# A change to a kernel

A Trainium2 kernel in raw Bass. Each change is traced through the code before it is run; then its result is given, and at the end why.

## The inputs

From the reference program:

~~~python
D_MODEL = 1024
BATCH = 1
SEQ = 512
DEPTH = 1
HEAD_DIM = 64
NSA_HEADS = 8
NSA_KV_HEADS = 2
NSA_GROUP = NSA_HEADS // NSA_KV_HEADS
SB_HEADS = 8
CMP_LEN = 32
CMP_STRIDE = 16
CMP_HIDDEN = 256
SEL_LEN = 64
SEL_TOPK = 4
WINDOW = 512
Q_BLOCK = 128
N_BUCKETS = 32
MAX_DISTANCE = 128
D_FF = 4 * D_MODEL
EPS = 1e-6
NEG = -1e30
FORCE_BONUS = 1e4
NSA_Q_W = NSA_HEADS * HEAD_DIM
NSA_KV_W = NSA_KV_HEADS * HEAD_DIM
SB_W = SB_HEADS * HEAD_DIM
SPLITS = (NSA_Q_W, 6 * NSA_KV_W, 3 * NSA_HEADS, 3 * SB_W, 2 * D_MODEL)
IN_COLS = sum(SPLITS)
kernel_name = 'hybrid_nsa_stickbreaking_block'
_drawn_inputs = setup_inputs
def setup_inputs(seed: int = 0) -> dict:
    key = jax.random.key(seed)
    ks = jax.random.split(key, 20)
    def nrm(k, shape, scale):
        return jax.random.normal(k, shape, jnp.float32) * scale
    flat_in = CMP_LEN * HEAD_DIM
    return {
        'x': nrm(ks[0], (BATCH, SEQ, D_MODEL), 1.0),
        'norm_attn': 1.0 + nrm(ks[1], (DEPTH, D_MODEL), 0.1),
        'w_in': nrm(ks[2], (DEPTH, D_MODEL, IN_COLS), D_MODEL ** -0.5),
        'rel_bias': nrm(ks[3], (N_BUCKETS, NSA_HEADS), 0.5),
        'cmp_k_pe': nrm(ks[4], (DEPTH, CMP_LEN, HEAD_DIM), 0.1),
        'cmp_k_w1': nrm(ks[5], (DEPTH, flat_in, CMP_HIDDEN), flat_in ** -0.5),
        'cmp_k_b1': nrm(ks[6], (DEPTH, CMP_HIDDEN), 0.02),
        'cmp_k_w2': nrm(ks[7], (DEPTH, CMP_HIDDEN, HEAD_DIM), CMP_HIDDEN ** -0.5),
        'cmp_v_pe': nrm(ks[8], (DEPTH, CMP_LEN, HEAD_DIM), 0.1),
        'cmp_v_w1': nrm(ks[9], (DEPTH, flat_in, CMP_HIDDEN), flat_in ** -0.5),
        'cmp_v_b1': nrm(ks[10], (DEPTH, CMP_HIDDEN), 0.02),
        'cmp_v_w2': nrm(ks[11], (DEPTH, CMP_HIDDEN, HEAD_DIM), CMP_HIDDEN ** -0.5),
        'w_up_nsa': nrm(ks[12], (DEPTH, NSA_Q_W, D_MODEL), NSA_Q_W ** -0.5),
        'w_up_sb': nrm(ks[13], (DEPTH, SB_W, D_MODEL), SB_W ** -0.5),
        'w_out': nrm(ks[14], (DEPTH, D_MODEL, D_MODEL), D_MODEL ** -0.5),
        'norm_mlp': 1.0 + nrm(ks[15], (DEPTH, D_MODEL), 0.1),
        'w_ff1': nrm(ks[16], (DEPTH, D_MODEL, D_FF), D_MODEL ** -0.5),
        'w_ff2': nrm(ks[17], (DEPTH, D_FF, D_MODEL), D_FF ** -0.5),
        'norm_final': 1.0 + nrm(ks[18], (D_MODEL,), 0.1),
    }
def setup_inputs(seed=0):
    import zlib
    import numpy as np
    out = dict(_drawn_inputs(seed))
    spreads = {}
    factors = {'cmp_k_pe': 24.838, 'cmp_k_b1': 64.0, 'cmp_v_pe': 3.828, 'cmp_v_b1': 8.0}
    for name, (base, spread) in spreads.items():
        noise = np.random.default_rng([zlib.crc32(name.encode()), seed]).standard_normal(out[name].shape)
        drawn = base * np.exp(spread * noise) if base else spread * noise
        out[name] = __import__('jax').numpy.asarray(drawn.astype(out[name].dtype))
    for name, factor in factors.items():
        out[name] = (out[name] * factor).astype(out[name].dtype)
    return out
~~~

## The kernel

This version passes the check below. Parts that the changes do not touch are left out, as marked.

~~~python
import math
from contextlib import ExitStack
import numpy as np
import concourse.bass as bass
from concourse import mybir
F32 = mybir.dt.float32
F32R = mybir.dt.float32r
BF16 = mybir.dt.bfloat16
U32 = mybir.dt.uint32
ALU = mybir.AluOpType
ACT = mybir.ActivationFunctionType
AX = mybir.AxisListType
P = 128
T = 512
D = 1024
# ... lines 16 to 20 left out
HG = H // G
PAIRS = 4
# ... lines 23 to 30 left out
QF = 4
EPS = 1e-6
ALL = slice(0, P)
ALL_T = slice(0, T)
# ... lines 35 to 37 left out
FORCE = 1e4
P_CK, P_CV, P_V, P_KS, P_KW, P_QN = 0, 1, 2, 4, 5, 6
P_SV, P_SQK, P_GM = 10, 14, 22
P_UP = P_GM + 16
# ... lines 42 to 50 stand in the diff
GM_IN_ATT = 12
GM_SB = 4
# ... lines 53 to 57 left out
NS_PRODUCTS = [0, 0, 24 - NS_AHEAD] + [2, 4, 3, 4, 4, 4, 3, 4] * 7 + [2, 4, 3, 4, 4] + [8, 6, 4, 0, 0]
# ... lines 59 to 66 left out
def bank_plan():
    order = [(("pan", 0), 0), (("pan", 1), 1), (("v", 0), 2), (("v", 1), 3), ("rms", 6), ("vec0", 7), (("v", 2), 4),
# ... lines 69 to 84 left out
    order += [(("s", u), u % 3) for u in range(UNITS)]
    order += [(("t", u), 3 + u % 2) for u in range(UNITS)]
    order += [(("ons", p), 5) for p in range(PAIRS)]
    for n in range(KT):
# ... lines 89 to 97 stand in the diff
    seen, use = {}, {}
    for name, b in order:
        assert name not in use, name
        use[name] = (b, seen.get(b, 0))
# ... lines 102 to 105 left out
def panel_product(p):
    if P_V <= p < P_V + 2:
        return "v", RT - 1
    if P_SV <= p < P_SV + RING:
        return "pan", p - RING
    if p < P_GM:
        return "pan", p
    if p < P_UP:
        return "gm", p - P_GM
    if p < P_OUT:
        return "up1", p - P_UP
    if p < P_FF:
        return "out", p - P_OUT
    if p < P_FF2:
# ... lines 120 to 151 stand in the diff
def later_use(name, i):
    b, use = USE[name]
# ... lines 154 to 160 left out
def block_kernel(nc, xT, panels, w_gn, norms, rel_bias, pe, w1, b1, w2, onehot, cst, outT):
    with ExitStack() as ctx:
# ... lines 163 to 165 left out
        def place(name, shape, dt=F32, at=None):
            size = int(np.prod(shape[1:])) * (2 if dt == BF16 else 4)
            size += (-size) % 64
            start = top[0] if at is None else at
            if at is None:
                top[0] += size
            assert start + size <= limit, (name, start + size - limit)
            return nc.alloc_sbuf_tensor_at(name, shape, dt, offset=start)
        def sem(name):
            return ctx.enter_context(nc.semaphore(name))
        whi = place("whi", [P, RING, 8, P], F32R)
        at_wlo = top[0]
        wlo = place("wlo", [P, RING, 8, P], F32R)
        wraw = [place(f"wraw{i}", [P, 8, P], at=at_wlo + 4096 * i) for i in range(RING)]
        rstd_b = place("rstd_b", [P, T])
        tmp_at = top[0]
        tmp = place("tmp", [P, 2, T])
# ... lines 183 to 198 left out
        at_sbv = top[0]
# ... lines 200 to 306 left out
        h2 = place("h2", [P, 2, KT, T], F32R, at=at_q)
        h2h, h2l = h2[:, 0], h2[:, 1]
        r_h = place("r_h", [P, 2 * 8, T], F32R, at=at_sbv)
        r_l = place("r_l", [P, 2 * 8, T], F32R, at=at_sbv + 32768)
        h2raw = place("h2raw", [P, KT, T], at=at_sbv + 49152)
        tt = place("tt", [P, 2, 4, 4, T // 2], F32R, at=after_kept)
        th, tl = tt[:, 0], tt[:, 1]
        sh = place("sh", [P, 4, 4, P], F32R, at=at_sbq + 4096)
        land = place("land", [P, 8, P], at=at_sbq + 12288)
# ... lines 316 to 331 stand in the diff
        full = [sem(f"bank{i}_full") for i in range(8)]
        free = [sem(f"bank{i}_free") for i in range(8)]
        def where(name):
            return name if isinstance(name, list) else USE[name]
        def claim(eng, name):
            b, n = where(name)
            if not (isinstance(n, int) and n == 0):
                eng.wait_ge(free[b], n)
            return bank[b]
        def filled(ins, name):
            ins.then_inc(full[where(name)[0]], 1)
        def result(eng, name):
            b, n = where(name)
            eng.wait_ge(full[b], n + 1)
            return bank[b]
        def emptied(ins, name):
            ins.then_inc(free[where(name)[0]], 1)
        def stored(eng, name):
            b, n = where(name)
            eng.wait_ge(free[b], n + 1)
# ... lines 352 to 355 left out
        w_in = [sem(f"panel_in{i}") for i in range(RING)]
        sv_in = [sem(f"stick_value_panel_in{c}") for c in range(RING)]
        w_hi, w_lo, w_used = sem("panel_hi"), sem("panel_lo"), sem("panel_low_half_used")
# ... lines 359 to 370 left out
        o_hi, qm_done = sem("mixer_out_hi"), sem("masked_queries")
        s_exp, s_rec, s_nrm, s_pv = sem("scores_exp"), sem("sum_reciprocal"), sem("probs_ready"), sem("sparse_pv")
        sig_done, mxs, m_hi, m_lo = sem("gates"), sem("mixed"), sem("mixed_hi"), sem("mixed_lo")
        x_sq, x_ss, h2hi, h2lo, rs2 = sem("x_squared"), sem("x_sqsum"), sem("h2_hi"), sem("h2_lo"), sem("rstd2_ready")
        r_sq, r_hi, r_lo = sem("relu_squared"), sem("r_hi"), sem("r_lo")
        raw_h2, hx_raw, hx_hi, hx_lo = sem("h2_raw"), sem("h2_sums"), sem("h2_sums_hi"), sem("h2_sums_lo")
        s_raw, s_hi, s_lo = sem("weight_sums"), sem("weight_sums_hi"), sem("weight_sums_lo")
        pa_hi, pa_lo, pd_hi, pd_lo = sem("pair_first_hi"), sem("pair_first_lo"), sem("pair_second_hi"), sem("pair_second_lo")
        s3_used, u2_ready, u2_copied, v_ready = sem("third_sum_used"), sem("u2_in_bank"), sem("u2_copied"), sem("v_in_bank")
# ... lines 380 to 401 stand in the diff
        def stick_pv_done(eng, h):
            result(eng, ("osb", h // 2))
        def sparse_pv_done(eng, run):
# ... lines 405 to 407 left out
            else:
                eng.wait_ge(s_pv, p + 1)
# ... lines 410 to 420 left out
        def _(sp):
            def panel(p, i=0):
                if p >= RING:
                    sp.wait_ge(w_used, p - RING + 1 + RING * i)
                sp.dma_start(wraw[p % RING][:], panels[p + RING * i].rearrange("p (k m) -> p k m", k=8)).then_inc(w_in[p % RING], 16)
            def panel_loop(first, last):
                rounds = (last - first) // RING
                with sp.Fori(0, rounds) as i:
                    for j in range(RING):
                        panel(first + j, i)
                for p in range(first + RING * rounds, last):
                    panel(p)
# ... lines 433 to 466 left out
            for p in range(P_SQK, P_SQK + RING):
                sp.wait_ge(w_used, p - 2 * RING + 1)
                sp.dma_start(wraw[p % RING][:], panels[p].rearrange("p (k m) -> p k m", k=8)).then_inc(w_in[p % RING], 16)
            panel_loop(P_SQK + RING, P_GM + GM_SB + 4)
            for q in range(PAIRS):
# ... lines 472 to 474 left out
                sp.dma_start(hank[:, q], bass.AP(vf.tensor, 3 * P + 2 * T * q, [[1, P], [HG * 2 * T, G], [1, T]])).then_inc(hank_in[q], 16)
            panel_loop(P_GM + GM_SB + 5, P_UP + RING)
            sparse_pv_done(sp, 4 * PAIRS - 1)
# ... lines 478 to 509 stand in the diff
            sp.wait_ge(out_sem, 16 * 2 * KT)
        @block.gpsimd
        def _(pool):
# ... lines 513 to 518 left out
            for got, done, half in ((first_hi, first_lo, slice(0, 4)), (w_hi, w_lo, slice(4, 8))):
                pool.wait_ge(got, 1)
                nc.gpsimd.tensor_tensor(wlo[:, 0, half], wraw[0][:, half], whi[:, 0, half].bitcast(F32), ALU.subtract).then_inc(done, 1)
            for p in range(RING, P_SV):
                low(p)
            for c in range(RING):
                pool.wait_ge(w_hi, P_SV + c + 1)
# ... lines 526 to 532 stand in the diff
            for p in range(P_SQK + RING * rounds, N_PLAIN):
                low(p)
        @block.scalar
        def _(act):
# ... lines 537 to 543 left out
            def split(p):
                s = slot(p)
                act.wait_ge(w_in[s], landed(p))
                if p >= RING:
                    result(act, in_slot_ahead_of(p))
                A(whi[:, s], wraw[s][:], ACT.Copy).then_inc(w_hi, 1)
# ... lines 550 to 712 left out
            exp_and_ln()
            for n in range(KT):
# ... lines 715 to 720 stand in the diff
                if n >= 2:
# ... lines 722 to 796 stand in the diff
                split(P_FF2 + 28 + n)
                stored(act, ("f2", 24 + n))
# ... lines 799 to 816 left out
        def _(dve):
# ... lines 818 to 1087 left out
            for n in range(KT):
# ... lines 1089 to 1098 left out
                V.tensor_tensor(a[:], a[:], b[:], ALU.add).then_inc(mxs, 1)
                dve.wait_ge(m_hi, n + 1)
                V.tensor_tensor(hl[:, n], a[:], hh[:, n].bitcast(F32), ALU.subtract).then_inc(m_lo, 1)
            dve.wait_ge(xres_in, 16 * RING)
            def add_sq(n, sq, acc, got, done):
                dve.wait_ge(got, n + 1)
                if n == 0:
                    V.tensor_copy(acc, sq).then_inc(done, 1)
# ... lines 1107 to 1112 stand in the diff
                emptied(ins, ("out", n))
                dve.wait_ge(h2hi, n + 1)
# ... lines 1115 to 1120 stand in the diff
            V.tensor_tensor(tr[:, T3], h2raw[:, 4:8, far], h2raw[:, 0:4, far], ALU.subtract).then_inc(hx_raw, 1)
            dve.wait_ge(x_ss_hi, 1)
            V.tensor_tensor(x_ss_r[:, 1], mx[0][:], x_ss_r[:, 0].bitcast(F32), ALU.subtract).then_inc(x_ss_lo, 1)
            dve.wait_ge(hx_raw, 1)
            V.tensor_tensor(tr[:, T2], h2raw[:, 4:8, far], tr[:, T1], ALU.subtract).then_inc(hx_raw, 1)
            dve.wait_ge(hx_raw, 3)
            V.tensor_tensor(tr[:, T4], h2raw[:, 4:8, near], tr[:, T2], ALU.subtract).then_inc(hx_raw, 1)
            for i in range(4):
                if i == 2:
# ... lines 1130 to 1135 stand in the diff
            def hidden_low(nr):
# ... lines 1137 to 1178 stand in the diff
                V.tensor_tensor(t, a[:, near], t, ALU.add).then_inc(c11_made, 1)
                dve.wait_ge(c11_made, 2 * j + 1)
                V.tensor_tensor(t, a[:, far], t, ALU.add).then_inc(c11_made, 1)
# ... lines 1182 to 1243 stand in the diff
                if j + 1 < N_SEVEN:
                    third_sum(j + 1)
                    pair_first_low(j + 1, 0)
                c22(j)
                if j + 1 < N_SEVEN:
# ... lines 1249 to 1255 stand in the diff
            hidden_low(8 * QF - 1)
            for n in range(4):
                add_product(("f2", 24 + n), n)
# ... lines 1259 to 1276 left out
        def _(pe_):
# ... lines 1278 to 1624 left out
            for n in range(2):
                panel(P_FF + n, ("ff", 0, n), h2h, h2l, 21, 24, tilewise=True)
            b = claim(pe_, "rms2")
            pe_.wait_ge(x_ss_lo, 1)
# ... lines 1629 to 1636 stand in the diff
                for k in range(4):
                    ins = M(o[:, 0:T // 2], wl[:, k], x[:, 0, k], start=False, stop=(stop and k == 3), skip_group_check=True)
                return ins
            def by_weight():
                return [(a, k) for a in range(3) for k in range(KT)]
            def last_rows_last():
                return [(a, k) for a in range(3) for k in range(6)] + [(a, k) for k in (6, 7) for a in (0, 2, 1)]
            def second_product(m, order, first=0, last=24):
                p, name = P_FF2 + m, ("f2", m)
                s, q = slot(p), m // 8
                b = bank[where(name)[0]]
                for i in range(first, last):
                    a, k = order[i]
                    if i == 0:
                        claim(pe_, name)
                        pe_.wait_ge(w_lo, p + 1)
                    if m % 8 == 0 and k >= 6:
                        if a == 1:
                            pe_.wait_ge(r_lo, 8 * q + k + 1)
                        else:
                            pe_.wait_ge(r_hi, 8 * q + k + 1)
                    elif i == 0 and m % 8 == 0:
                        pe_.wait_ge(r_lo, 8 * q + 6)
                    ins = M(b[:], (wlo if a == 0 else whi)[:, s, k, :], (r_l if a == 1 else r_h)[:, q % 2 * 8 + k], start=(i == 0), stop=(i == 23))
                    if a == 0 and k == KT - 1:
                        ins.then_inc(w_used, 1)
# ... lines 1663 to 1693 stand in the diff
            def total(t):
                b = claim(pe_, ("rms3", t))
# ... lines 1696 to 1729 left out
        add = np.where((n == own[:, None]) | (n == 0), FORCE, np.where(n <= own[:, None], 0.0, -FORCE))
# ... lines 1731 to 1734 left out
def kernel(**inputs):
# ... lines 1736 to 1738 left out
    w_in = a["w_in"][0]
    order = np.concatenate([np.arange(64) + 64 * h for j in range(PAIRS) for h in (j, j + HG)])
# ... lines 1741 to 1750 left out
    ff1 = cols(a["w_ff1"][0])
    ff2 = [cols(a["w_ff2"][0][D * q:D * q + D]) for q in range(QF)]
    parts = [cols(kvc(0)), cols(kvc(1)), cols(kvc(3)), cols(kvc(5)), cols(kvc(2)), cols(kvc(4)),
             cols(w_in[:, 0:512][:, order]), cols(sb[:, 1024:1536])]
    for p in range(PAIRS):
# ... lines 1756 to 1764 stand in the diff
    w_gn = w_in[:, 1280:1304].reshape(KT, P, 24).transpose(1, 0, 2)
    norms = np.stack([a["norm_attn"][0], a["norm_mlp"][0], a["norm_final"]]).reshape(3, KT, P).transpose(2, 0, 1)
# ... lines 1767 to 1777 left out
    args = [nc.dram_tensor(k, v.shape, mybir.dt.from_np(v.dtype), kind="ExternalInput").ap() for k, v in arrays.items()]
    args.append(nc.dram_tensor("out_0_dram", (P, KT, T), F32, kind="ExternalOutput").ap())
# ... lines 1780 to 1783 left out
~~~

## The check

Each version is built for the chip and then run in the instruction-level simulator with its race detector on. The run must end, and the outputs must be finite and agree with the reference within bounds. A version can fail by a data race, a semaphore race, a deadlock, NaN or inf, wrong values, a read of memory that it has not written, or a refusal by the build. The simulator fills memory that was never written with NaN and refuses most reads of bytes that still belong to an earlier tile. The race detector takes semaphore waits and drains, with what follows from them, as order. Queue order serves between TensorE's matmuls and transposes, except in the row-tile case below; on another engine it does not order a compute instruction's write after an earlier compute instruction's read, whatever the distance. It also counts as data races, when nothing orders them, two engines on one PSUM bank and 32-partition quadrant, reads included; two matmuls from different row tiles of one tiling mode into one bank and quadrant; and two Pool instructions in which different Q7 cores both read or both write the same 16 partitions, the cores being counted from each operand's start partition. A wait on an engine's compute instruction covers its earlier compute instructions. Most reads of SBUF or PSUM bytes last written under another tensor's name are refused, padding included.

## Change 1, to the kernel above

~~~diff
--- before.py
+++ after.py
@@ -42,9 +42,9 @@
 P_OUT = P_UP + 8
 P_FF = P_OUT + 8
 RING = 4
-P_FF2 = P_FF + 8
+P_FF2 = P_FF + 4
 N_PLAIN = P_FF2 + 32
-N_SEVEN = 4 * 3
+N_SEVEN = 2 + 4 * 3
 NPANEL = P_FF + 64
 X_EARLY = 6
 WARM = 9
@@ -89,9 +89,11 @@
         order += [(("up0", n), 2 * (n % 2)), (("up1", n), 2 * (n % 2) + 1)]
     order += [(("out", n), 4 + n % 2) for n in range(KT)]
     order += [("rms2", 6)]
-    order += [(("ff", 0, n), n % 4) for n in range(8)]
+    order += [(("ff", 0, n), (0, 1, 4, 5)[n]) for n in range(4)]
     for j in range(N_SEVEN):
-        order += [(("wa", j), j % 2), (("wx", j), 2), (("wr", j), 3), (("f2", 2 * j), 4), (("f2", 2 * j + 1), 5)]
+        order += [(("wa", j), j % 2), (("wx", j), 2), (("wr", j), 3)]
+        if j >= 2:
+            order += [(("f2", 2 * j - 4), 4), (("f2", 2 * j - 3), 5)]
     order += [(("f2", 24 + n), 4 + n % 2) for n in range(4)]
     order += [(("end", t, n), 4 * t + n) for t in range(2) for n in range(4)]
     order += [(("rms3", t), t) for t in range(2)]
@@ -120,32 +122,59 @@
         return "ff", 0, p - P_FF
     return "f2", p - P_FF2
 def slot(p):
+    if p < P_FF + 2:
+        return p % RING
     if p < P_FF2:
-        return p % RING
+        return 2 + p % 2
     m = p - P_FF2
-    return m % 2 if m < 2 * N_SEVEN else (2, 0, 1, 3)[m % 4]
+    return m % 2 if m < 24 else (2, 0, 1, 3)[m % 4]
 def source(p):
     if p < P_FF2:
         return p
     m = p - P_FF2
-    return P_FF2 + 4 * (m // 2) + 2 + m % 2 if m < 2 * N_SEVEN else P_FF2 + 2 * N_SEVEN + m
+    return P_FF + 8 + 4 * (m // 2) + 2 + m % 2 if m < 24 else P_FF + 32 + m
+def pair_source(j, o):
+    return P_FF + 4 + 2 * j + o if j < 2 else P_FF + 4 * j + o
+def pair_slot(j):
+    return 0 if j < 2 else 2
+def landings():
+    count = [13 * 16] * RING
+    got = {}
+    def land(name, s):
+        count[s] += 16
+        got[name] = count[s]
+    land(("pair", 0), 0)
+    land(P_FF + 2, 2)
+    land(P_FF + 3, 3)
+    land(("pair", 1), 0)
+    land(("pair", 2), 2)
+    for m in range(32):
+        if m % 2 == 0 and m < 22:
+            land(("pair", 3 + m // 2), 2)
+        land(P_FF2 + m, slot(P_FF2 + m))
+    return got
+LANDED = landings()
 def in_slot_ahead_of(p):
+    if p < P_FF + 2:
+        return panel_product(p - RING)
     if p < P_FF2:
-        return panel_product(p - RING)
+        return "ff", 0, p - P_FF - 2
     m = p - P_FF2
     if m < 2:
-        return "ff", 0, 6 + m
+        return (("wx", 1), ("wr", 1))[m]
     if m < 24:
         return "f2", m - 2
     return (("wx", N_SEVEN - 1), ("f2", 22), ("f2", 23), ("wr", N_SEVEN - 1))[m - 24] if m < 28 else ("f2", m - 4)
 def sum_slots():
-    s = [(0, 1, 2, 3)]
+    s = [(0, 1, 2, 3), (5, 6, 7, 8), (9, 10, 11, 12), (0, 1, 2, 3)]
     spare = 4
-    for j in range(1, N_SEVEN):
+    for j in range(4, N_SEVEN):
         s1, s2, s3, s4 = s[-1]
         s.append((spare, s3, s2, s1))
         spare = s4
     return s
+def sums_ahead(j):
+    return 4 * {1: 2, 2: 1}.get(j, j)
 S1, S2, S3, S4 = range(4)
 SUM_SLOTS = sum_slots()
 T1, T3, T2, T4 = range(4)
@@ -316,16 +345,25 @@
         sl = place("sl", [P, 4, 4, P], F32R, at=at_sbv + 65536)
         tr = place("tr", [P, 4, 4, T // 2], at=after_kept + 16384)
         sr = place("sr", [P, 4, 4, P], at=at_sbv + 65536)
+        more_sums = []
+        for g, at in enumerate((at_sbv + 16384, at_sbv + 49152)):
+            more_sums.append((place(f"sh{g}", [P, 4, 4, P], F32R, at=at), place(f"sl{g}", [P, 4, 4, P], F32R, at=at + 8192), place(f"sr{g}", [P, 4, 4, P], at=at + 8192)))
+        land2 = place("land2", [P, 8, P], at=at_sbv + 32768 + 12288)
+        tmp2 = place("tmp2", [P, 2, T], at=at_sbv + 74752)
+        def second_raw(j):
+            return land2 if j == 2 else land
+        def joined(j):
+            return tmp2 if j % 2 else tmp
         u2s = place("u2s", [P, T // 2], at=at_sbv + 73728)
         def sum_hi(j, i):
             c = SUM_SLOTS[j][i]
-            return sh[:, c] if c < 4 else whi[:, 3, 0:4]
+            return whi[:, 3, 0:4] if c == 4 else sh[:, c] if c < 4 else more_sums[(c - 5) // 4][0][:, (c - 5) % 4]
         def sum_raw(j, i):
             c = SUM_SLOTS[j][i]
-            return sr[:, c] if c < 4 else wraw[3][:, 0:4]
+            return wraw[3][:, 0:4] if c == 4 else sr[:, c] if c < 4 else more_sums[(c - 5) // 4][2][:, (c - 5) % 4]
         def sum_lo(j, i):
             c = SUM_SLOTS[j][i]
-            return sl[:, c] if c < 4 else wlo[:, 3, 0:4]
+            return wlo[:, 3, 0:4] if c == 4 else sl[:, c] if c < 4 else more_sums[(c - 5) // 4][1][:, (c - 5) % 4]
         fin_sq = place("fin_sq", [P, 2, T], at=after_kept)
         fin_ss = place("fin_ss", [P, T], at=after_kept + 4096)
         bank = [ctx.enter_context(nc.psum_tensor(f"bank{i}", [P, T], F32)) for i in range(8)]
@@ -380,22 +418,18 @@
         c11_made, c22_made, pos2 = sem("c11_parts_joined"), sem("c22_parts_joined"), sem("second_tile_relu")
         x_copied, c12_copied, u2_made, c21_made = sem("m2_high_copied"), sem("c12_high_copied"), sem("u2_made"), sem("c21_made")
         pos1 = sem("first_tile_relu")
+        land2_in = sem("pair_two_second_in")
         m7_copied, land_in = sem("m7_copied"), sem("pair_second_in")
         y_sq, y_ss, rs3, y_fin = sem("y_squared"), sem("y_sqsum"), sem("rstd3_ready"), sem("y_final")
         vf = nc.dram_tensor("bias_by_distance", [H, 2 * T], F32, kind="Internal").ap()
         def qm_steps(p):
             return 6 + (4 if p else 0) + 2 * p
         def landed(p):
-            if p < P_FF2:
+            if p < P_FF + 2:
                 return 16 * (p // RING + (1 if p < P_SV else 0))
-            m = p - P_FF2
-            if m < 2 * N_SEVEN:
-                return 16 * (source(p) // RING)
-            if slot(p) == 3:
-                return 16 * (P_FF2 // RING + (m - 24) // 4)
-            return 16 * ((P_FF2 + 4 * N_SEVEN + 4 * ((m - 24) // 4) + (0, 2, 3, 1)[m % 4]) // RING)
+            return LANDED[p]
         def landed_first(j):
-            return 16 * ((P_FF2 + 4 * j) // RING)
+            return LANDED["pair", j]
         def gate_tile(i):
             return gm[:, i, :] if i < GM_IN_ATT else gm2[:, i - GM_IN_ATT, :]
         SB_A = [(0, 0, T), (1, T, 2 * T), (2, 2 * T, SBW)]
@@ -478,32 +512,50 @@
             for n in range(RING):
                 sp.dma_start(x_res[:, 2 * n:2 * n + 2], xT[2 * n:2 * n + 2].rearrange("k p t -> p k t")).then_inc(xres_in, 16)
                 panel(P_UP + RING + n)
-            panel_loop(P_UP + 2 * RING, P_FF2)
-            def late_panel(p):
+            panel_loop(P_UP + 2 * RING, P_FF + 2)
+            def late_panel(p, used):
+                sp.wait_ge(w_used, used + 1)
                 sp.dma_start(wraw[slot(p)][:], panels[source(p)].rearrange("p (k m) -> p k m", k=8)).then_inc(w_in[slot(p)], 16)
-            def pair_panel(j, o, dst, landed):
-                sp.dma_start(dst[:], panels[P_FF2 + 4 * j + o].rearrange("p (k m) -> p k m", k=8)).then_inc(landed, 16)
-            for j in range(N_SEVEN):
-                if j == 0:
-                    sp.wait_ge(w_used, P_FF + 5)
-                else:
+            def pair_first(j):
+                s = pair_slot(j)
+                sp.dma_start(wraw[s][:], panels[pair_source(j, 0)].rearrange("p (k m) -> p k m", k=8)).then_inc(w_in[s], 16)
+            def pair_second(j):
+                sp.dma_start(second_raw(j)[:], panels[pair_source(j, 1)].rearrange("p (k m) -> p k m", k=8)).then_inc(land2_in if j == 2 else land_in, 16)
+            pair_second(0)
+            sp.wait_ge(w_used, P_OUT + 6 + 1)
+            pair_first(0)
+            late_panel(P_FF + 2, P_FF)
+            sp.wait_ge(pd_lo, 1)
+            pair_second(1)
+            late_panel(P_FF + 3, P_FF + 1)
+            pair_second(2)
+            sp.wait_ge(w_used, P_FF + 2 + 1)
+            pair_first(2)
+            result(sp, ("wx", 0))
+            pair_first(1)
+            result(sp, ("wx", 1))
+            late_panel(P_FF2, P_FF + 3)
+            result(sp, ("wx", 2))
+            pair_first(3)
+            sp.wait_ge(pd_lo, 2)
+            pair_second(3)
+            result(sp, ("wr", 1))
+            late_panel(P_FF2 + 1, P_FF + 3)
+            for j in range(3, N_SEVEN):
+                if j > 3:
                     result(sp, ("wx", j - 1))
-                pair_panel(j, 0, wraw[2], w_in[2])
-                if j:
+                    pair_first(j)
                     sp.wait_ge(pd_lo, j)
-                pair_panel(j, 1, land, land_in)
-                for o in range(2):
-                    sp.wait_ge(w_used, P_FF2 + 2 * j - 2 + o + 1)
-                    late_panel(P_FF2 + 2 * j + o)
+                    pair_second(j)
+                for m in (2 * j - 4, 2 * j - 3):
+                    late_panel(P_FF2 + m, P_FF2 + m - 2)
             for n in range(8):
-                m = 2 * N_SEVEN + n
+                m = 24 + n
                 if n == 0:
                     result(sp, ("wx", N_SEVEN - 1))
                 elif n == 3:
                     result(sp, ("wr", N_SEVEN - 1))
-                else:
-                    sp.wait_ge(w_used, P_FF2 + (m - 3 if n < 3 else m - 4) + 1)
-                late_panel(P_FF2 + m)
+                late_panel(P_FF2 + m, P_FF2 + (21, 22, 23, 23)[n] if n < 4 else P_FF2 + m - 4)
             for t in range(2):
                 for n in range(0, KT, t + 1):
                     output(sp, t, n)
@@ -526,7 +578,7 @@
                 for k in range(0, KT, 2):
                     ins = nc.gpsimd.tensor_tensor(svw_l[:, c, k:k + 2], svraw[c][:, k:k + 2], svw_h[:, c, k:k + 2].bitcast(F32), ALU.subtract)
                 ins.then_inc(w_lo, 1)
-            rounds = (P_FF2 - P_SQK) // RING
+            rounds = (P_FF + 2 - P_SQK) // RING
             with pool.Fori(0, rounds) as i:
                 for p in range(P_SQK, P_SQK + RING):
                     low(p, i)
@@ -715,6 +767,23 @@
                 act.wait_ge(mxs, n + 1)
                 A(hh[:, n], mx[2 * (n % 2)][:], ACT.Copy).then_inc(m_hi, 1)
                 split(P_UP + n + RING)
+            def pair_first_high(j):
+                slot_j = pair_slot(j)
+                act.wait_ge(w_in[slot_j], landed_first(j))
+                result(act, (("out", 6), ("wx", 0), ("ff", 0, 2))[j] if j < 3 else ("wx", j - 1))
+                A(whi[:, slot_j], wraw[slot_j][:], ACT.Copy).then_inc(pa_hi, 1)
+            def second_landed(eng, j):
+                if j == 2:
+                    eng.wait_ge(land2_in, 16)
+                else:
+                    eng.wait_ge(land_in, 16 * (j + 1 if j < 2 else j))
+            def pair_second_high(j):
+                second_landed(act, j)
+                result(act, (("out", 7), ("wr", 0), ("ff", 0, 3))[j] if j < 3 else ("wr", j - 1))
+                A(whi[:, pair_slot(j) + 1, 4:8], second_raw(j)[:, 4:8], ACT.Copy).then_inc(pd_hi, 1)
+            def sum_high(j, i):
+                act.wait_ge(s_raw, sums_ahead(j) + i + 1)
+                A(sum_hi(j, i), sum_raw(j, i), ACT.Copy).then_inc(s_hi, 1)
             for n in range(KT):
                 stored(act, ("out", n))
                 A(h2h[:, n], x_res[:, n], ACT.Copy, scale=nrm[:, 1, n:n + 1]).then_inc(h2hi, 1)
@@ -722,75 +791,107 @@
                     act.wait_ge(x_ss, n - 1)
                 A(tmp[:, n % 2], x_res[:, n], ACT.Square).then_inc(x_sq, 1)
                 A(h2raw[:, n], x_res[:, n], ACT.Copy, scale=nrm[:, 1, n:n + 1]).then_inc(raw_h2, 1)
-                split(P_OUT + n + RING)
+                if n < 6:
+                    split(P_OUT + n + RING)
+                if n == 6:
+                    pair_first_high(0)
+                    for i in range(4):
+                        sum_high(0, i)
             act.wait_ge(x_ss, KT)
             A(x_ss_r[:, 0], mx[0][:], ACT.Copy).then_inc(x_ss_hi, 1)
             for i in range(4):
+                if i == 2:
+                    split(P_FF + 2)
                 act.wait_ge(hx_raw, i + 1)
                 A(th[:, i], tr[:, i], ACT.Copy).then_inc(hx_hi, 1)
+            pair_second_high(0)
             ps = result(act, "rms2")
             emptied(A(rstd_b[:], ps[:], ACT.Ln, bias=epsc[:], scale=1.0 / D), "rms2")
             stored(act, "rms2")
             A(rstd_b[:], rstd_b[:], ACT.Exp, scale=-0.5).then_inc(rs2, 1)
             def hidden_high(nr):
                 q, n = divmod(nr, 8)
-                t = tmp[:, n % 2]
+                t = (tmp if nr < 4 else joined((nr - 4) // 2))[:, n % 2]
                 A(r_h[:, q % 2 * 8 + n], t, ACT.Square).then_inc(r_hi, 1)
                 A(t, t, ACT.Square).then_inc(r_sq, 1)
-            def pair_first_high(j):
-                act.wait_ge(w_in[2], landed_first(j))
-                result(act, ("wx", j - 1) if j else ("ff", 0, 4))
-                A(whi[:, 2], wraw[2][:], ACT.Copy).then_inc(pa_hi, 1)
-            def pair_second_high(j):
-                act.wait_ge(land_in, 16 * (j + 1))
-                result(act, ("wr", j - 1) if j else ("ff", 0, 5))
-                A(whi[:, 3, 4:8], land[:, 4:8], ACT.Copy).then_inc(pd_hi, 1)
-            def sum_high(j, i):
-                act.wait_ge(s_raw, 4 * j + i + 1)
-                A(sum_hi(j, i), sum_raw(j, i), ACT.Copy).then_inc(s_hi, 1)
-            for n in range(8):
-                if n < 4:
-                    split(P_FF + n + RING)
+            def plain_high(n):
                 stored(act, ("ff", 0, n))
                 hidden_high(n)
-                if n == 4:
-                    pair_first_high(0)
-                if n == 5:
-                    for i in range(4):
-                        sum_high(0, i)
-                if n >= 6:
-                    split(P_FF2 + n - 6)
+            def first_tile_high(j):
+                act.wait_ge(pos1, j + 1)
+                hidden_high(4 + 2 * j)
+            def second_tile_high(j):
+                act.wait_ge(pos2, j + 1)
+                hidden_high(5 + 2 * j)
+            def m2_high(j):
+                if j != 1:
+                    act.wait_ge(r_lo, 2 * j + 1 if j else 3)
+                A(joined(j)[:, 0, 0:T // 2], result(act, ("wx", j))[:, 0:T // 2], ACT.Copy).then_inc(x_copied, 1)
+            def m7_high(j):
+                act.wait_ge(s3_used, j + 1)
+                if j != 1:
+                    act.wait_ge(r_lo, 2 * j + 2 if j else 4)
+                A(joined(j)[:, 1, T // 2:T], bank[3][:, 0:T // 2], ACT.Copy).then_inc(m7_copied, 1)
+            def u2_high(j):
+                if j:
+                    stored(act, ("wr", j - 1))
+                act.wait_ge(u2_ready, j + 1)
+                A(u2s[:], bank[j % 2][:, 0:T // 2], ACT.Copy).then_inc(u2_copied, 1)
             def c12_high(j):
-                A(tmp[:, 0, T // 2:T], result(act, ("wa", j))[:, 0:T // 2], ACT.Copy).then_inc(c12_copied, 1)
-            for j in range(N_SEVEN):
-                if j:
-                    c12_high(j - 1)
-                    act.wait_ge(pos1, j)
-                    hidden_high(8 + 2 * j - 2)
+                A(joined(j)[:, 0, T // 2:T], result(act, ("wa", j))[:, 0:T // 2], ACT.Copy).then_inc(c12_copied, 1)
+            split(P_FF + 3)
+            plain_high(0)
+            plain_high(1)
+            pair_first_high(2)
+            plain_high(2)
+            m2_high(0)
+            for i in range(4):
+                sum_high(2, i)
+            plain_high(3)
+            m7_high(0)
+            pair_first_high(1)
+            u2_high(0)
+            for i in range(4):
+                sum_high(1, i)
+            pair_second_high(1)
+            pair_second_high(2)
+            c12_high(0)
+            m2_high(1)
+            first_tile_high(0)
+            m7_high(1)
+            second_tile_high(0)
+            u2_high(1)
+            split(P_FF2)
+            m2_high(2)
+            c12_high(1)
+            first_tile_high(1)
+            m7_high(2)
+            second_tile_high(1)
+            pair_first_high(3)
+            u2_high(2)
+            split(P_FF2 + 1)
+            for i in range(4):
+                sum_high(3, i)
+            split(P_FF2 + 2)
+            split(P_FF2 + 3)
+            for j in range(3, N_SEVEN):
+                c12_high(j - 1)
+                first_tile_high(j - 1)
                 pair_second_high(j)
-                if j:
-                    act.wait_ge(pos2, j)
-                    hidden_high(8 + 2 * j - 1)
-                    stored(act, ("wr", j - 1))
-                act.wait_ge(r_lo, 8 + 2 * j - 1)
-                A(tmp[:, 0, 0:T // 2], result(act, ("wx", j))[:, 0:T // 2], ACT.Copy).then_inc(x_copied, 1)
-                act.wait_ge(s3_used, j + 1)
-                act.wait_ge(r_lo, 8 + 2 * j)
-                A(tmp[:, 1, T // 2:T], bank[3][:, 0:T // 2], ACT.Copy).then_inc(m7_copied, 1)
+                second_tile_high(j - 1)
+                m2_high(j)
+                m7_high(j)
                 if j + 1 < N_SEVEN:
                     pair_first_high(j + 1)
-                act.wait_ge(u2_ready, j + 1)
-                A(u2s[:], bank[j % 2][:, 0:T // 2], ACT.Copy).then_inc(u2_copied, 1)
-                split(P_FF2 + 2 * j + 2)
+                u2_high(j)
+                split(P_FF2 + 2 * j - 2)
                 if j + 1 < N_SEVEN:
                     for i in range(4):
                         sum_high(j + 1, i)
-                split(P_FF2 + 2 * j + 3)
+                split(P_FF2 + 2 * j - 1)
             c12_high(N_SEVEN - 1)
-            act.wait_ge(pos1, N_SEVEN)
-            hidden_high(8 * QF - 2)
-            act.wait_ge(pos2, N_SEVEN)
-            hidden_high(8 * QF - 1)
+            first_tile_high(N_SEVEN - 1)
+            second_tile_high(N_SEVEN - 1)
             split(P_FF2 + 26)
             split(P_FF2 + 27)
             for n in range(4):
@@ -1107,6 +1208,41 @@
                 else:
                     dve.wait_ge(done, n)
                     V.tensor_tensor(acc, acc, sq, ALU.add).then_inc(done, 1)
+            def first_sums(j):
+                if j == 2:
+                    dve.wait_ge(land2_in, 16)
+                else:
+                    dve.wait_ge(land_in, 16 * (j + 1 if j < 2 else j))
+                second, first = second_raw(j), wraw[pair_slot(j)]
+                V.tensor_tensor(sum_raw(j, S1), second[:, 0:4], second[:, 4:8], ALU.add).then_inc(s_raw, 1)
+                dve.wait_ge(w_in[pair_slot(j)], landed_first(j))
+                if j >= 4:
+                    dve.wait_ge(s3_used, j)
+                dve.wait_ge(s_raw, sums_ahead(j) + 1)
+                V.tensor_tensor(sum_raw(j, S2), sum_raw(j, S1), first[:, 0:4], ALU.subtract).then_inc(s_raw, 1)
+            def third_sum(j):
+                if j >= 4:
+                    dve.wait_ge(u2_ready, j)
+                V.tensor_tensor(sum_raw(j, S3), wraw[pair_slot(j)][:, 0:4], second_raw(j)[:, 0:4], ALU.subtract).then_inc(s_raw, 1)
+            def fourth_sum(j):
+                if j >= 4:
+                    dve.wait_ge(v_ready, j)
+                dve.wait_ge(s_raw, sums_ahead(j) + 2)
+                V.tensor_tensor(sum_raw(j, S4), wraw[pair_slot(j)][:, 4:8], sum_raw(j, S2), ALU.subtract).then_inc(s_raw, 1)
+            def sum_low(j, i):
+                dve.wait_ge(s_raw, sums_ahead(j) + 4)
+                dve.wait_ge(s_hi, sums_ahead(j) + i + 1)
+                V.tensor_tensor(sum_lo(j, i), sum_raw(j, i), sum_hi(j, i).bitcast(F32), ALU.subtract).then_inc(s_lo, 1)
+            def pair_first_low(j, half):
+                dve.wait_ge(s_raw, sums_ahead(j) + 3 + half)
+                dve.wait_ge(pa_hi, 1 + {1: 2, 2: 1}.get(j, j))
+                k, c = slice(4 * half, 4 * half + 4), pair_slot(j)
+                V.tensor_tensor(wlo[:, c, k], wraw[c][:, k], whi[:, c, k].bitcast(F32), ALU.subtract).then_inc(pa_lo, 1)
+            def pair_second_low(j):
+                dve.wait_ge(s_raw, sums_ahead(j) + 3)
+                dve.wait_ge(pd_hi, j + 1)
+                c = pair_slot(j) + 1
+                V.tensor_tensor(wlo[:, c, 4:8], second_raw(j)[:, 4:8], whi[:, c, 4:8].bitcast(F32), ALU.subtract).then_inc(pd_lo, 1)
             for n in range(KT):
                 ps = result(dve, ("out", n))
                 ins = V.tensor_tensor(x_res[:, n], ps[:], x_res[:, n], ALU.add)
@@ -1115,6 +1251,13 @@
                 V.scalar_tensor_tensor(out=h2l[:, n], in0=x_res[:, n], scalar=nrm[:, 1, n:n + 1], in1=h2h[:, n].bitcast(F32),
                                        op0=ALU.mult, op1=ALU.subtract).then_inc(h2lo, 1)
                 add_sq(n, tmp[:, n % 2], mx[0][:], x_sq, x_ss)
+                if n == 6:
+                    first_sums(0)
+                    third_sum(0)
+                    fourth_sum(0)
+                    pair_first_low(0, 0)
+                    pair_first_low(0, 1)
+                    sum_low(0, S3)
             near, far = slice(0, T // 2), slice(T // 2, T)
             dve.wait_ge(raw_h2, KT)
             V.tensor_tensor(tr[:, T1], h2raw[:, 0:4, far], h2raw[:, 0:4, near], ALU.subtract).then_inc(hx_raw, 1)
@@ -1130,6 +1273,8 @@
                     dve.wait_ge(hx_raw, 4)
                 dve.wait_ge(hx_hi, i + 1)
                 V.tensor_tensor(tl[:, i], tr[:, i], th[:, i].bitcast(F32), ALU.subtract).then_inc(hx_lo, 1)
+            pair_second_low(0)
+            sum_low(0, S2)
             dve.wait_ge(rs2, 1)
             def positive(out, src, cols):
                 return V.scalar_tensor_tensor(out=out, in0=src, scalar=0.0, in1=rstd_b[:, cols], op0=ALU.max, op1=ALU.mult)
@@ -1137,42 +1282,13 @@
                 q, n = divmod(nr, 8)
                 row = q % 2 * 8 + n
                 dve.wait_ge(r_sq, nr + 1)
-                V.tensor_tensor(r_l[:, row], tmp[:, n % 2], r_h[:, row].bitcast(F32), ALU.subtract).then_inc(r_lo, 1)
+                t = (tmp if nr < 4 else joined((nr - 4) // 2))[:, n % 2]
+                V.tensor_tensor(r_l[:, row], t, r_h[:, row].bitcast(F32), ALU.subtract).then_inc(r_lo, 1)
             def add_product(name, n):
                 ps = result(dve, name)
                 emptied(V.tensor_tensor(x_res[:, n], ps[:], x_res[:, n], ALU.add), name)
-            def first_sums(j):
-                dve.wait_ge(land_in, 16 * (j + 1))
-                V.tensor_tensor(sum_raw(j, S1), land[:, 0:4], land[:, 4:8], ALU.add).then_inc(s_raw, 1)
-                dve.wait_ge(w_in[2], landed_first(j))
-                if j:
-                    dve.wait_ge(s3_used, j)
-                dve.wait_ge(s_raw, 4 * j + 1)
-                V.tensor_tensor(sum_raw(j, S2), sum_raw(j, S1), wraw[2][:, 0:4], ALU.subtract).then_inc(s_raw, 1)
-            def third_sum(j):
-                if j:
-                    dve.wait_ge(u2_ready, j)
-                V.tensor_tensor(sum_raw(j, S3), wraw[2][:, 0:4], land[:, 0:4], ALU.subtract).then_inc(s_raw, 1)
-            def fourth_sum(j):
-                if j:
-                    dve.wait_ge(v_ready, j)
-                dve.wait_ge(s_raw, 4 * j + 2)
-                V.tensor_tensor(sum_raw(j, S4), wraw[2][:, 4:8], sum_raw(j, S2), ALU.subtract).then_inc(s_raw, 1)
-            def sum_low(j, i):
-                dve.wait_ge(s_raw, 4 * j + 4)
-                dve.wait_ge(s_hi, 4 * j + i + 1)
-                V.tensor_tensor(sum_lo(j, i), sum_raw(j, i), sum_hi(j, i).bitcast(F32), ALU.subtract).then_inc(s_lo, 1)
-            def pair_first_low(j, half):
-                dve.wait_ge(s_raw, 4 * j + 3 + half)
-                dve.wait_ge(pa_hi, j + 1)
-                k = slice(4 * half, 4 * half + 4)
-                V.tensor_tensor(wlo[:, 2, k], wraw[2][:, k], whi[:, 2, k].bitcast(F32), ALU.subtract).then_inc(pa_lo, 1)
-            def pair_second_low(j):
-                dve.wait_ge(s_raw, 4 * j + 3)
-                dve.wait_ge(pd_hi, j + 1)
-                V.tensor_tensor(wlo[:, 3, 4:8], land[:, 4:8], whi[:, 3, 4:8].bitcast(F32), ALU.subtract).then_inc(pd_lo, 1)
             def c11(j):
-                a, x, t = bank[j % 2], bank[2], tmp[:, 0, near]
+                a, x, t = bank[j % 2], bank[2], joined(j)[:, 0, near]
                 dve.wait_ge(x_copied, j + 1)
                 emptied(V.tensor_tensor(t, x[:, far], t, ALU.add), ("wx", j))
                 stored(dve, ("wx", j))
@@ -1182,62 +1298,108 @@
                 dve.wait_ge(c11_made, 2 * j + 2)
                 positive(t, t, near)
             def m7_low(j):
-                t = tmp[:, 1, far]
+                t = joined(j)[:, 1, far]
                 dve.wait_ge(m7_copied, j + 1)
                 V.tensor_tensor(t, bank[3][:, far], t, ALU.add).then_inc(c22_made, 1)
             def u2(j):
                 dve.wait_ge(u2_copied, j + 1)
                 V.tensor_tensor(u2s[:], bank[j % 2][:, far], u2s[:], ALU.add).then_inc(u2_made, 1)
             def c22(j):
-                a, t = bank[j % 2], tmp[:, 1, far]
+                a, t = bank[j % 2], joined(j)[:, 1, far]
                 dve.wait_ge(v_ready, j + 1)
                 dve.wait_ge(c22_made, 3 * j + 1)
                 V.tensor_tensor(t, a[:, near], t, ALU.add).then_inc(c22_made, 1)
                 dve.wait_ge(c22_made, 3 * j + 2)
                 V.tensor_tensor(t, a[:, far], t, ALU.add).then_inc(c22_made, 1)
             def c12(j):
-                t = tmp[:, 0, far]
+                t = joined(j)[:, 0, far]
                 dve.wait_ge(c12_copied, j + 1)
                 emptied(V.tensor_tensor(t, bank[j % 2][:, far], t, ALU.add), ("wa", j))
                 stored(dve, ("wa", j))
                 positive(t, t, far).then_inc(pos1, 1)
             def c21(j):
-                r, t = result(dve, ("wr", j)), tmp[:, 1, near]
+                r, t = result(dve, ("wr", j)), joined(j)[:, 1, near]
                 dve.wait_ge(u2_made, j + 1)
                 V.tensor_tensor(t, r[:, near], u2s[:], ALU.add).then_inc(c21_made, 1)
                 dve.wait_ge(c21_made, j + 1)
                 emptied(V.tensor_tensor(t, r[:, far], t, ALU.add), ("wr", j))
                 stored(dve, ("wr", j))
                 dve.wait_ge(c22_made, 3 * j + 3)
-                positive(tmp[:, 1], tmp[:, 1], ALL_T).then_inc(pos2, 1)
-            for n in range(8):
+                positive(joined(j)[:, 1], joined(j)[:, 1], ALL_T).then_inc(pos2, 1)
+            def plain_positive(n):
                 ps = result(dve, ("ff", 0, n))
                 if n >= 2:
                     dve.wait_ge(r_lo, n - 1)
                 emptied(positive(tmp[:, n % 2], ps[:], ALL_T), ("ff", 0, n))
+            for n in range(2):
+                plain_positive(n)
                 hidden_low(n)
-                if n == 5:
-                    first_sums(0)
-                    third_sum(0)
-                    fourth_sum(0)
-                if n == 6:
-                    pair_first_low(0, 0)
-                    pair_first_low(0, 1)
-                    sum_low(0, S3)
-            for j in range(N_SEVEN):
-                if j:
-                    c12(j - 1)
-                    c21(j - 1)
-                    hidden_low(8 + 2 * j - 2)
+            plain_positive(2)
+            sum_low(0, S1)
+            hidden_low(2)
+            c11(0)
+            first_sums(2)
+            third_sum(2)
+            fourth_sum(2)
+            sum_low(0, S4)
+            plain_positive(3)
+            hidden_low(3)
+            m7_low(0)
+            first_sums(1)
+            third_sum(1)
+            fourth_sum(1)
+            u2(0)
+            pair_first_low(1, 0)
+            pair_first_low(1, 1)
+            c22(0)
+            sum_low(1, S3)
+            c21(0)
+            pair_first_low(2, 0)
+            c12(0)
+            sum_low(1, S2)
+            c11(1)
+            m7_low(1)
+            hidden_low(4)
+            hidden_low(5)
+            pair_first_low(2, 1)
+            sum_low(1, S1)
+            u2(1)
+            pair_second_low(1)
+            sum_low(1, S4)
+            sum_low(2, S3)
+            c22(1)
+            sum_low(2, S2)
+            c21(1)
+            c11(2)
+            c12(1)
+            pair_second_low(2)
+            hidden_low(6)
+            m7_low(2)
+            hidden_low(7)
+            sum_low(2, S1)
+            u2(2)
+            sum_low(2, S4)
+            add_product(("f2", 0), 0)
+            first_sums(3)
+            third_sum(3)
+            pair_first_low(3, 0)
+            c22(2)
+            fourth_sum(3)
+            pair_first_low(3, 1)
+            sum_low(3, S3)
+            add_product(("f2", 1), 1)
+            for j in range(3, N_SEVEN):
+                c12(j - 1)
+                c21(j - 1)
+                hidden_low(2 * j + 2)
                 sum_low(j, S2)
-                if j:
-                    hidden_low(8 + 2 * j - 1)
+                hidden_low(2 * j + 3)
                 pair_second_low(j)
                 c11(j)
                 m7_low(j)
                 sum_low(j, S1)
                 sum_low(j, S4)
-                add_product(("f2", 2 * j), 2 * j % 8)
+                add_product(("f2", 2 * j - 4), (2 * j - 4) % 8)
                 if j + 1 < N_SEVEN:
                     first_sums(j + 1)
                 u2(j)
@@ -1249,7 +1411,7 @@
                     fourth_sum(j + 1)
                     pair_first_low(j + 1, 1)
                     sum_low(j + 1, S3)
-                add_product(("f2", 2 * j + 1), (2 * j + 1) % 8)
+                add_product(("f2", 2 * j - 3), (2 * j - 3) % 8)
             c12(N_SEVEN - 1)
             c21(N_SEVEN - 1)
             hidden_low(8 * QF - 2)
@@ -1629,8 +1791,7 @@
             for part in (1, 0):
                 ins = M(b[:], ones_r[:], x_ss_r[:, part], start=(part == 1), stop=(part == 0))
             filled(ins, "rms2")
-            for n in range(2, 8):
-                panel(P_FF + n, ("ff", 0, n), h2h, h2l)
+            panel(P_FF + 2, ("ff", 0, 2), h2h, h2l)
             def products(o, wh, wl, x, start, stop):
                 for k in range(4):
                     M(o[:], wh[:, k], x[:, :, k], start=(start and k == 0), stop=False, skip_group_check=True)
@@ -1663,31 +1824,74 @@
                     if i == 23:
                         filled(ins, name)
             near, far = slice(0, T // 2), slice(T // 2, T)
-            pe_.wait_ge(hx_lo, 4)
-            for j in range(N_SEVEN):
+            def m1(j):
+                c = pair_slot(j)
                 a = claim(pe_, ("wa", j))
-                pe_.wait_ge(pa_lo, 2 * j + 1)
-                products(a, whi[:, 2, 0:4], wlo[:, 2, 0:4], h2[:, :, 0:4, near], True, False)
+                pe_.wait_ge(pa_lo, 2 * {1: 2, 2: 1}.get(j, j) + 1)
+                products(a, whi[:, c, 0:4], wlo[:, c, 0:4], h2[:, :, 0:4, near], True, False)
+            def m2(j):
+                c = pair_slot(j)
                 x = claim(pe_, ("wx", j))
-                pe_.wait_ge(pa_lo, 2 * j + 2)
-                filled(products(x, whi[:, 2, 4:8], wlo[:, 2, 4:8], h2[:, :, 4:8, near], True, True), ("wx", j))
+                pe_.wait_ge(pa_lo, 2 * {1: 2, 2: 1}.get(j, j) + 2)
+                filled(products(x, whi[:, c, 4:8], wlo[:, c, 4:8], h2[:, :, 4:8, near], True, True), ("wx", j))
+            def m7(j):
                 r = claim(pe_, ("wr", j))
                 pe_.wait_ge(s_lo, 4 * j + 1)
                 products(r, sum_hi(j, S3), sum_lo(j, S3), tt[:, :, T3], True, False).then_inc(s3_used, 1)
-                second_product(2 * j, by_weight())
+            def m6(j):
                 pe_.wait_ge(c11_made, 2 * j + 2)
                 pe_.wait_ge(s_lo, 4 * j + 2)
-                products(a, sum_hi(j, S2), sum_lo(j, S2), tt[:, :, T2], False, False).then_inc(u2_ready, 1)
-                second_product(2 * j + 1, by_weight(), 0, 12)
+                products(bank[j % 2], sum_hi(j, S2), sum_lo(j, S2), tt[:, :, T2], False, False).then_inc(u2_ready, 1)
+            def m5(j):
                 pe_.wait_ge(u2_made, j + 1)
                 pe_.wait_ge(s_lo, 4 * j + 3)
-                products(a, sum_hi(j, S1), sum_lo(j, S1), tt[:, :, T1], False, False).then_inc(v_ready, 1)
-                second_product(2 * j + 1, by_weight(), 12, 24)
+                products(bank[j % 2], sum_hi(j, S1), sum_lo(j, S1), tt[:, :, T1], False, False).then_inc(v_ready, 1)
+            def m4(j):
+                c = pair_slot(j) + 1
+                pe_.wait_ge(c22_made, 3 * j + 1)
+                pe_.wait_ge(pd_lo, j + 1)
+                filled(products(bank[3], whi[:, c, 4:8], wlo[:, c, 4:8], tt[:, :, T4], False, True), ("wr", j))
+            def m3(j):
                 pe_.wait_ge(c22_made, 3 * j + 3)
                 pe_.wait_ge(s_lo, 4 * j + 4)
-                filled(products(a, sum_hi(j, S4), sum_lo(j, S4), h2[:, :, 4:8, far], False, True), ("wa", j))
-                pe_.wait_ge(pd_lo, j + 1)
-                filled(products(r, whi[:, 3, 4:8], wlo[:, 3, 4:8], tt[:, :, T4], False, True), ("wr", j))
+                filled(products(bank[j % 2], sum_hi(j, S4), sum_lo(j, S4), h2[:, :, 4:8, far], False, True), ("wa", j))
+            m1(0)
+            m2(0)
+            pe_.wait_ge(hx_lo, 4)
+            m7(0)
+            panel(P_FF + 3, ("ff", 0, 3), h2h, h2l, 0, 12)
+            m6(0)
+            panel(P_FF + 3, ("ff", 0, 3), h2h, h2l, 12, 24)
+            m5(0)
+            m1(1)
+            m4(0)
+            m3(0)
+            m2(1)
+            m7(1)
+            m1(2)
+            m6(1)
+            m2(2)
+            m5(1)
+            m4(1)
+            m3(1)
+            m7(2)
+            m6(2)
+            second_product(0, last_rows_last())
+            m5(2)
+            second_product(1, by_weight())
+            m4(2)
+            m3(2)
+            for j in range(3, N_SEVEN):
+                m1(j)
+                m2(j)
+                m7(j)
+                second_product(2 * j - 4, by_weight())
+                m6(j)
+                second_product(2 * j - 3, by_weight(), 0, 12)
+                m5(j)
+                second_product(2 * j - 3, by_weight(), 12, 24)
+                m4(j)
+                m3(j)
             second_product(24, last_rows_last())
             for m in range(25, 28):
                 second_product(m, by_weight())
@@ -1756,9 +1960,9 @@
         parts += [cols(sb[:, P * p:P * p + P]), cols(sb[:, 512 + P * p:512 + P * p + P])]
     parts += [cols(gates), up, cols(a["w_out"][0])]
     parts.append(ff1[0:8])
-    for j in range(N_SEVEN):
-        q, i = divmod(j, 4)
-        parts += [ff1[8 + 2 * j:10 + 2 * j], ff2[q][2 * i:2 * i + 2]]
+    for m in range(0, 24, 2):
+        q, i = divmod(m, 8)
+        parts += [ff1[8 + m:10 + m], ff2[q][i:i + 2]]
     parts.append(ff2[QF - 1])
     panels = np.concatenate(parts)
     assert panels.shape == (NPANEL, P, KT * P), panels.shape
~~~

### Trace

1. Hunks in order.
- Constants: `P_FF2 = P_FF + 4`, `N_SEVEN = 14`; four plain hidden panels instead of eight.
- Bank plan: `ff` on banks 0, 1, 4, 5; `f2` products begin with j = 2.
- `slot`, `source`, `pair_slot`, `landings`, `sum_slots`, `sums_ahead`: new weight slots and counts.
- SBUF: `more_sums` at `at_sbv + 16384` and `+ 49152`, `land2` at `at_sbv + 45056`, `tmp2` at `at_sbv + 74752`.
- Semaphore `land2_in`; `landed` reads a table.
- SP, ACT, DVE, PE: the first three pairs are written out by hand, then a loop runs from j = 3.
- Host: panel packing for 12 pairs of f2 panels.

2. Panel counts. Host packing gives 8 ff1 panels, then 12 groups of four, then 8: 64 in all, which matches `NPANEL`. `source(P_FF2)` is P_FF + 8 + 2 = P_FF + 10, the first ff2 panel after two ff1 panels. `pair_source(2, 0)` is P_FF + 8, and `pair_source(13, 0)` is P_FF + 52, the last group. For m = 24 the source is P_FF + 56. These agree.

3. Semaphore order of sums. `sums_ahead` gives 0, 8, 4, 12 for j = 0, 1, 2, 3, and DVE issues `first_sums` as 0, 2, 1, 3; ACT runs `sum_high` in the same order. `s_lo` is made in the order 0, 1, 2, 3, each S3, S2, S1, S4, which matches PE's `4 * j + 1` to `4 * j + 4`. `pa_lo` uses {1: 2, 2: 1}. PE waits 2·2+2 = 6 for m2(1). DVE issues pair_first_low as (0), (0), (1,0), (1,1), (2,0), (2,1).

4. Does that last order disagree with the index map? `pa_hi` follows ACT's order 0, 2, 1, so `1 + {1:2}` is right there. For `pa_lo`, m1(1) waits for 5 and m2(1) for 6, which are the increments of pair 2, a later DVE instruction. m1(2) waits for only 3, met by (1, 0). On the PE queue m1(1) comes before m1(2), so PE already holds `pa_lo >= 6` after m2(1), and m1(2) follows m2(1). So m2(1) needs pair_first_low(2, 1), issued on DVE after hidden_low(5), which comes after c11(1).

5. Question: can DVE reach that increment? m1(1) needs pa_lo 5, that is pair_first_low(2, 0), which follows c21(0). c21(0) needs `("wr", 0)` full, made by m4(0). On PE, m4(0) is issued after m1(1). So PE m1(1) waits for DVE pair_first_low(2, 0), whose queue is behind c21(0), which waits for PE m4(0), queued behind m1(1). This looks like a cycle, so the counts need care.

6. Correcting step 4 by re-reading DVE's issue order from the diff: `pair_first_low(1, 0)`, `pair_first_low(1, 1)` come after `u2(0)`, before `c22(0)`; `pair_first_low(2, 0)` comes after `c21(0)`. Pair 0 yields 2, pair 1 yields 3 and 4, and pair 2 yields 5 and 6. PE's line is `pe_.wait_ge(pa_lo, 2 * {1: 2, 2: 1}.get(j, j) + 1)`. For j = 1 this is 5. PE's order is `m5(0)`, `m1(1)`, `m4(0)`, `m3(0)`. The value 5 is therefore needed before m4(0) is issued.

7. Does any other line raise `pa_lo`? Only `pair_first_low` holds `.then_inc(pa_lo, 1)` in the printed lines; ACT raises `pa_hi`. Before c21(0), DVE has issued exactly pair_first_low(0,0), (0,1), (1,0), (1,1): `pa_lo` = 4. c21(0) begins with `result(dve, ("wr", j))`, a wait on `full[3]`. The filler of `("wr", 0)` is m4(0) alone, since m7(0) raises only `s3_used`. Bank 3's earlier fills are counted in the plan, so the wait is for this one.

8. Can DVE pass c22(0) at least? It waits `v_ready >= 1`, raised by m5(0), ahead of m1(1). So DVE arrives at c21(0) and stops there. PE stops in m1(1) with pa_lo 4 against 5. ACT cannot release either: neither semaphore is raised by it. The circle is closed on every schedule.

9. Remaining places. `land2[:, 4:8]` occupies at_sbv + 47104 to 49152, exactly `r_l` row 7 (32768 + 7·2048). DVE's `pair_second_low(2)` reads it and `hidden_low(7)` writes it. Between them the waits are r_sq 7, m7_copied 3 and r_sq 8. ACT's hidden_high(7) depends on pos1 2, pos2 2, s3_used 3 and r_lo 6, all from DVE instructions before `pair_second_low(2)`. That read is thus unordered with the later write on DVE; the Trainium skill warns that consecutive DVE work is no data fence. It would be a data race, but its place lies beyond the point where DVE stops in step 8.

10. `more_sums` against `r_h` and `r_l` rows 8 to 15: the first writes are hidden_high(8) and hidden_low(8), in trip j = 3, after c12_high(2) has waited for `("wa", 2)`, filled by m3(2), the last reader. This closes. `tmp2` ends at at_sbv + 78848, 4096 bytes beyond u2s; its neighbours are in omitted lines.

11. Weighing. The forecast is a stop: PE in m1(1) waits for `pa_lo` 5, DVE in c21(0) waits for `("wr", 0)`, and each stands ahead of what the other needs. It is certain on every schedule and is met before the land2 race of step 9, whose instructions never issue.

Verdict before the run: it deadlocks (chance of passing: 3 in 100).

### Result

The version deadlocked.

~~~text
DeadlockException: Deadlock detected!
simulate(): machine quiescent with 34 timeline(s) still parked — deadlock:
  core 0 I-1855: parked on SemWait { wait: SyncWait { sync_type: semaphore, id: 103, ant_name: Some("bank3_full"), wait_mode: sem_ge_imm, wait_value: Some(44), wait_reg: None }, receive_overhead_ns: 8 }
  core 0 I-3701: parked on SemWait { wait: SyncWait { sync_type: semaphore, id: 103, ant_name: Some("bank3_full"), wait_mode: sem_ge_imm, wait_value: Some(44), wait_reg: None }, receive_overhead_ns: 11 }
  core 0 I-436: parked on SemWait { wait: SyncWait { sync_type: semaphore, id: 102, ant_name: Some("bank2_full"), wait_mode: sem_ge_imm, wait_value: Some(34), wait_reg: None }, receive_overhead_ns: 0 }
  core 0 I-686: parked on SemWait { wait: SyncWait { sync_type: semaphore, id: 147, ant_name: Some("panel_hi"), wait_mode: sem_ge_imm, wait_value: Some(59), wait_reg: None }, receive_overhead_ns: 35 }
[cut]
~~~

## Trying a fix

Steps 6 to 8 found it: the two parks on `bank3_full` 44 fit `("wr", 0)` in `c21(0)` and `pair_second_high(1)`; PE's own park is cut. PE's `pa_lo` counts must follow DVE's order, 0, 1, 2. Step 9's unordered `land2` read needs a wait.

~~~diff
--- before.py
+++ after.py
@@ -1376,4 +1376,5 @@
             hidden_low(6)
             m7_low(2)
+            dve.wait_ge(pd_lo, 3)
             hidden_low(7)
             sum_low(2, S1)
@@ -1828,10 +1829,10 @@
                 c = pair_slot(j)
                 a = claim(pe_, ("wa", j))
-                pe_.wait_ge(pa_lo, 2 * {1: 2, 2: 1}.get(j, j) + 1)
+                pe_.wait_ge(pa_lo, 2 * j + 1)
                 products(a, whi[:, c, 0:4], wlo[:, c, 0:4], h2[:, :, 0:4, near], True, False)
             def m2(j):
                 c = pair_slot(j)
                 x = claim(pe_, ("wx", j))
-                pe_.wait_ge(pa_lo, 2 * {1: 2, 2: 1}.get(j, j) + 2)
+                pe_.wait_ge(pa_lo, 2 * j + 2)
                 filled(products(x, whi[:, c, 4:8], wlo[:, c, 4:8], h2[:, :, 4:8, near], True, True), ("wx", j))
             def m7(j):
~~~

`m1(1)` now needs `pa_lo` 3 and `m2(1)` 4, both raised before `c22(0)`, so `m4(0)` can fill `("wr", 0)`. `m1(2)` and `m2(2)` wait for 5 and 6, reached after `c21(0)` and `hidden_low(5)`. The `pd_lo` wait counts an earlier DVE instruction, so it cannot stall in a circle. Sum, landing and bank counts agree on a recount. The main risk left is `tmp2`, whose neighbours are in left-out lines. Chance of passing: 77 in 100.

The patched version passed the check.

The pass bears out that the recounted waits open the ring; the added wait stands beyond the ring and has no part in that. The patched version was not run on a chip. The patch cures the fault and gives up no part of the change. The `pd_lo` hunk was not tested alone, so the race is not proven by a run. Tying 44 to `("wr", 0)` rests on left-out bank-plan lines. The risk named for `tmp2` did not show.

## Why change 1 failed

A count names the n-th increment in its producer's issue order, as the code's waits use it. The first kernel kept this by making and using pairs in index order. The swap fits `pa_hi`, which ACT raises for pairs 0, 2, 1. PE's wait for `pa_lo` 5 in `m1(1)` and DVE's wait for `("wr", 0)` in `c21(0)`, with the queue order of the two engines, close the ring, so a chip would hang too; that is not run.

For `land2`, the check's rule decides: DVE queue order does not order a write after an earlier read.

The trace in hindsight. The forecast was right, and by the real cause: steps 5 to 8 decide it. Step 9 is false in "all from DVE instructions": `s3_used` is raised on PE, by `products(r, ...)` in `m7`. Its finding survives by the code: what `m7(2)` itself waits for, bank 3 emptied by `c21(1)` and `s_lo` 9 from `sum_low(2, S3)`, stands before `pair_second_low(2)` on DVE. The skill's warning that step 9 cites concerns a read after a write; here a write follows a read, and the check's own rule applies. The patched version orders the two with `dve.wait_ge(pd_lo, 3)`; the race itself was not run here. Step 10 left the neighbours of `tmp2` to omitted lines; the passing run gives no sign of trouble there.

To carry over. When work on pairs is reordered and one semaphore counts it, list each producer's increments in its own engine's issue order and recompute every wait from that list; an index swap right for one engine's semaphore can be wrong for another's.
